# A change to a kernel

A Trainium2 kernel in raw Bass for eight cores. Each change is traced through the code before it is run; then its result is given, and at the end why.

## The inputs

From the reference program:

~~~python
D_MODEL = 1024
BATCH = 8
SEQ = 2048
DEPTH = 2
GRID_W = 64
CTX_LEN = 256
N_HEADS = 8
HEAD_DIM = 64
ATTN_W = N_HEADS * HEAD_DIM
CONV_W = 512
CONV_K = 3
NA_ROWS = 8
NA_COLS = 16
D_FF = 2816
N_EXPERTS = 8
TOP_K = 2
N_DENSE = (DEPTH + 1) // 2
N_MOE = DEPTH // 2
PROJ_W = 3 * ATTN_W + 3 * CONV_W
EPS = 1e-6
NEG_INF = -1e30
kernel_name = "hybrid_natten_shortconv_moe_dit_block"
def setup_inputs(seed: int = 0) -> dict:
    key = jax.random.key(seed)
    ks = jax.random.split(key, 26)
    f32 = jnp.float32
    D = D_MODEL
    def nrm(k, shape, scale):
        return jax.random.normal(k, shape, f32) * scale
    return {
        "x": nrm(ks[0], (BATCH, SEQ, D), 1.0),
        "c": nrm(ks[1], (BATCH, D), 1.0),
        "ctx": nrm(ks[2], (BATCH, CTX_LEN, D), 1.0),
        "c_ctx": nrm(ks[3], (D,), 1.0),
        "w_ada": nrm(ks[4], (DEPTH, D, 6 * D), 0.5 * D ** -0.5),
        "b_ada": nrm(ks[5], (DEPTH, 6 * D), 0.02),
        "norm_mix": 1.0 + nrm(ks[6], (DEPTH, D), 0.02),
        "norm_ffn": 1.0 + nrm(ks[7], (DEPTH, D), 0.02),
        "w_in": nrm(ks[8], (DEPTH, D, PROJ_W), D ** -0.5),
        "w_conv": nrm(ks[9], (DEPTH, CONV_K, CONV_W), CONV_K ** -0.5),
        "rpb": nrm(ks[10], (DEPTH, N_HEADS, 2 * NA_ROWS - 1, 2 * NA_COLS - 1), 0.2),
        "w_attn_out": nrm(ks[11], (DEPTH, ATTN_W, D), ATTN_W ** -0.5),
        "w_conv_out": nrm(ks[12], (DEPTH, CONV_W, D), CONV_W ** -0.5),
        "w_gate": nrm(ks[13], (DEPTH, D, 2 * D), D ** -0.5),
        "b_gate": nrm(ks[14], (DEPTH, 2 * D), 0.02),
        "w_out": nrm(ks[15], (DEPTH, D, D), D ** -0.5),
        "w_ffn_gate": nrm(ks[16], (N_DENSE, D, D_FF), D ** -0.5),
        "w_ffn_up": nrm(ks[17], (N_DENSE, D, D_FF), D ** -0.5),
        "w_ffn_down": nrm(ks[18], (N_DENSE, D_FF, D), D_FF ** -0.5),
        "w_router": nrm(ks[19], (N_MOE, D, N_EXPERTS), D ** -0.5),
        "w_exp_gate": nrm(ks[20], (N_MOE, N_EXPERTS, D, D_FF), D ** -0.5),
        "w_exp_up": nrm(ks[21], (N_MOE, N_EXPERTS, D, D_FF), D ** -0.5),
        "w_exp_down": nrm(ks[22], (N_MOE, N_EXPERTS, D_FF, D), D_FF ** -0.5),
        "norm_final": 1.0 + nrm(ks[23], (D,), 0.02),
    }
~~~

## The kernel

This version passes the check below. Parts that the changes do not touch are left out, as marked.

~~~python
from contextlib import ExitStack
import numpy as np
import concourse.bass as bass
import concourse.mybir as mybir
from concourse.bass_utils import run_bass_kernel_spmd
F32 = mybir.dt.float32
BF16 = mybir.dt.bfloat16
I32 = mybir.dt.int32
AF = mybir.ActivationFunctionType
ALU = mybir.AluOpType
AX = mybir.AxisListType
D = 1024
S_LAT = 2048
L_CTX = 256
T_ALL = S_LAT + L_CTX
DFF = 2816
NE = 8
NV = 304
TILES = [(0, 512), (512, 512), (1024, 512), (1536, 512), (2048, 256)]
GROUPS = [(0, 4), (4, 4), (8, 4), (12, 4), (16, 3), (19, 3)]
NEG = -1e30
BT = 128
NB = 39
NSA, NSB = 15, 3
# ... lines 25 to 28 left out
for _n, _w in (("wdesc", 8), ("thr", 16), ("bio", NB), ("sio", NS), ("pio", 1), ("seg", 128), ("iq", 128), ("tk", 32), ("ust", 128)):
    RC[_n] = (_o, _w)
    _o += _w
NRC = _o
# ... lines 33 to 38 stand in the diff
        self.name = name
        self.w = None
        self.r = []
class Chan:
# ... lines 43 to 46 left out
class Eng:
# ... lines 48 to 60 left out
    def sync_for(self, reads, writes, own=False):
        for b in reads:
            if b.w is not None:
                ch, cnt = b.w
                if ch is self.chan and self.is_pe:
                    continue
                self._wait(ch, cnt)
        for b in writes:
            if b.w is not None:
                ch, cnt = b.w
                if ch is not self.chan:
                    self._wait(ch, cnt)
            for ch, cnt in b.r:
                if ch is not self.chan or own:
                    self._wait(ch, cnt)
# ... lines 76 to 87 left out
    def op(self, fn, reads=(), writes=(), own=False):
        self.sync_for(reads, writes, own)
        ins = fn(self.eng)
        ins.then_inc(self.chan.sem, 1)
        self.chan.count += 1
        self._mark((self.chan, self.chan.count), reads, writes)
        return ins
# ... lines 95 to 98 left out
    def gather(self, chan, out, in_, idx, rows, reads=(), writes=()):
# ... lines 100 to 106 left out
    def scatter_add(self, chan, out, in_, idx, rows, reads=(), writes=()):
# ... lines 108 to 118 left out
    def dma(self, chan, out, in_, reads=(), writes=()):
        self.sync_for(reads, writes)
        ins = self.eng.dma_start(out=out, in_=in_)
        ins.then_inc(chan.sem, 16)
        chan.count += 16
        self._mark((chan, chan.count), reads, writes)
        return ins
# ... lines 126 to 134 left out
        self.sp = Eng(self, "sp", nc.sync)
# ... lines 136 to 149 left out
        self.lo = 16512
# ... lines 151 to 177 left out
        for _ in range(n):
# ... lines 179 to 189 left out
class Ring:
# ... lines 191 to 207 left out
    def get(self, j, ahead=None):
        upto = min(len(self.jobs), j + (self.n if ahead is None else ahead))
        while self.emitted < upto:
            i = self.emitted
            s = i % self.n
            for (off, a, b, src) in self.jobs[i]:
                dst = self.t[s][:, off:off + b] if a == 0 else self.view(s, off, a, b)
                self.q.dma(self.c[s], dst, src, writes=[self.b[s]])
# ... lines 216 to 218 left out
def build():
    nc = bass.Bass("TRN2", target_bir_lowering=False)
    def din(name, shape):
        return nc.dram_tensor(name, shape, F32, kind="ExternalInput").ap()
    xT_d = din("xT", [D, S_LAT])
# ... lines 224 to 231 stand in the diff
    wmix_d = din("wmix", [2, 19, 128, 3072])
    wffn_d = din("wffn", [8, 3, 128, 3072])
    wea_d = din("wea", [NE * NSA * 128, 4096])
    web_d = din("web", [NE * NSB * 128, 2048])
    rc_d = din("rc", [128, NRC])
    out_d = nc.dram_tensor("out", [S_LAT, D], F32, kind="ExternalOutput").ap()
    wa_d = nc.dram_tensor("wa16", [NE * NSA * 128, 4096], BF16).ap()
    wb_d = nc.dram_tensor("wb16", [NE * NSB * 128, 2048], BF16).ap()
    hs_d = nc.dram_tensor("hs", [S_LAT, D], BF16).ap()
    xk_d = nc.dram_tensor("xtok", [S_LAT + 128, D], F32).ap()
    with ExitStack() as ctx:
        fw = FW(nc, ctx)
        pe, act, dve, pool, sp = fw.pe, fw.act, fw.dve, fw.pool, fw.sp
        def sbt(stack, name, shape, dt):
            return fw.arena.take(stack, "s_" + name, shape, dt)
        def sbh(stack, name, shape, dt):
            return fw.arena.take(stack, "s_" + name, shape, dt, hi=True)
        xT = sbh(ctx, "xT", [128, 8, T_ALL], F32)
# ... lines 250 to 252 left out
        def hv(k, ti):
            t0, N = TILES[ti]
# ... lines 255 to 260 left out
        identb = sbt(ctx, "identb", [128, 128], BF16)
# ... lines 262 to 274 left out
        b_vecs, b_mod, b_amod, b_cond = Buf("vecs"), Buf("mod"), Buf("amod"), Buf("cond")
        b_const = Buf("const")
        b_idn = Buf("idn")
# ... lines 278 to 281 left out
        psbig = ctx.enter_context(nc.psum_tensor("psbig", [128, 3072], F32))
        banks = [psbig[:, i * 512:(i + 1) * 512] for i in range(6)]
        bbank = [Buf(f"pb{i}") for i in range(6)]
        ptb = [ctx.enter_context(nc.psum_tensor(f"ptb{i}", [128, 1024], BF16)) for i in range(2)]
        bptb = [Buf(f"ptb{i}") for i in range(2)]
        bank_i = [0]
        nb_mod = [5]
# ... lines 289 to 326 left out
        b_vecs.w = (ch_misc, ch_misc.count)
        b_idn.w = (ch_idb, ch_idb.count)
# ... lines 329 to 331 left out
        def load_xt(t):
            t0, N = TILES[t]
# ... lines 334 to 340 left out
        def mod_finish(l, pm, bpm, m0, m1, n):
            o0 = l * 96 + m0 * 2
            w_ = (m1 - m0) * 2
            dve.op(lambda e: e.tensor_tensor(out=modsb[:, o0:o0 + w_], in0=pm[:, m0 * 2:m1 * 2], in1=vecs[:, 16 + o0:16 + o0 + w_], op=ALU.add),
                   reads=[bpm, b_vecs], writes=[b_modl[l]])
            idx = 1 if n == 0 else 4
            no = (208 if n == 0 else 224) + l * 8
            for w in range(2):
                dve.op(lambda e: e.scalar_tensor_tensor(out=am4[:, l, n, :, w], in0=mod4[:, l, idx, :, w], scalar=1.0,
                                                        in1=vecs[:, no:no + 8], op0=ALU.add, op1=ALU.mult),
                       reads=[b_modl[l], b_vecs], writes=[b_amodl[l]])
        r1off = fw.arena.lo
        sbt(ctx, "xstg1", [128, 1024], F32)
        def mod1_gen(ring1):
            pm, bpm = banks[5], bbank[5]
            for i in range(80):
                l, m = (0, 16 + i) if i < 32 else (1, i - 32)
                s, bs = ring1.get(i)
                slab = ring1.view(s, 0, 8, 128)
                o = m * 2
                for k in range(8):
                    pe.op(lambda e: e.matmul(pm[:, o:o + 2], lhsT=slab[:, k, :], rhs=condS[:, 2 * k:2 * k + 2],
                                             start=(k == 0), stop=(k == 7)),
                          reads=[bs, b_cond], writes=[bpm])
                if i == 31:
                    mod_finish(0, pm, bpm, 16, 48, 1)
# ... lines 367 to 522 left out
        for l in range(2):
# ... lines 524 to 530 left out
            if not last:
                mix_jobs(ring, l, tl_q)
                with ExitStack() as ps:
# ... lines 534 to 540 left out
                    sp._wait(wr0.c[1], 16)
                    load_xt(2)
                    sp._wait(wr0.c[3], 16)
# ... lines 544 to 546 left out
                    pm, bpm = banks[4], bbank[4]
                    for m in range(16):
                        s, bs = wr0.get(m // 4)
# ... lines 550 to 555 left out
                    mod_finish(0, pm, bpm, 0, 16, 0)
                    for e_ in (act, dve, pool, sp):
                        e_._wait(pe.chan, pe.chan.count)
            with ExitStack() as mix:
                fw.arena.take(mix, f"s_mixpad{l}x", [128, 6144], BF16)
                halves = [[t for t in tl_q if t < 2], [t for t in tl_q if t >= 2]]
                wo_groups = WO_GROUPS
                yaT = sbt(mix, f"yaT{l}", [128, 4, S_LAT if last else T_ALL], BF16)
                bya = [Buf(f"ya{j}") for j in range(4)]
# ... lines 565 to 708 stand in the diff
                        for m in range(80):
                            ring1.add([(0, 0, 1024, wada1_d[m])])
# ... lines 711 to 716 stand in the diff
                            if hp == 0:
                                gn.to(9 * (ti + 2))
                            if ti in tl_q:
                                p_, bp_ = nb()
# ... lines 721 to 735 stand in the diff
                            nc4 = N // 128
                            for c in range(nc4):
                                for k in range(8):
# ... lines 739 to 760 stand in the diff
                    fw.barrier()
                with ExitStack() as cm:
                    ycT = sbt(cm, f"ycT{l}", [128, 4, S_LAT if last else T_ALL], BF16)
                    byc = [[Buf(f"yc{j}_{t}") for t in range(5)] for j in range(4)]
                    nb_mod[0] = 6
                    with ExitStack() as cv:
                        z = sbt(cv, f"z{l}", [128, S_LAT if last else T_ALL], F32)
# ... lines 768 to 790 stand in the diff
                            cast(1 if last else 2)
                            w_bg, w_cg, w_u = ring.view(s, 0, 8, 128), ring.view(s, 1024, 8, 128), ring.view(s, 2048, 8, 128)
                            for ti in tl_q:
                                t0, N = TILES[ti]
                                pss = []
                                for wv in (w_bg, w_cg, w_u):
                                    p_, bp_ = nb()
                                    for k in range(8):
                                        pe.op(lambda e: e.matmul(p_[:, :N], lhsT=wv[:, k, :], rhs=hv(k, ti),
                                                                 start=(k == 0), stop=(k == 7)),
                                              reads=[bs, bh[k][ti]], writes=[bp_])
                                    pss.append((p_, bp_))
                                act.op(lambda e: e.activation(out=bgs[:, t0:t0 + N], in_=pss[0][0][:, :N], func=AF.Copy),
                                       reads=[pss[0][1]], writes=[bbgs[ti]])
                                cc = t1[ci % 2]
                                bcc = bt1[ci % 2]
# ... lines 807 to 818 stand in the diff
                        jb = 8
                        g5 = None
                        for hi, hf in enumerate(halves):
                            if hi == 1:
                                nb_mod[0] = 5
                                bank_i[0] = 0
                                g5 = tok_norm(range(12), L) if last else norm_mod(l, 1, halves[0])
                                if last:
                                    woE = sbt(mg, "woE", [128, 2048], BF16)
# ... lines 828 to 831 left out
                            for m in range(8):
                                s, bs = ring.get(jb)
# ... lines 834 to 838 left out
                                for ti in hf:
                                    t0, N = TILES[ti]
                                    for half, (w_g, w_y, ysrc, bysrc) in enumerate(((w_g1, w_a, yaT, bya), (w_g2, w_c, ycT, byc))):
# ... lines 842 to 849 left out
                                        act.op(lambda e: e.activation(out=t1[half][:, :N], in_=pg[:, :N], func=AF.Sigmoid,
                                                                      bias=vcol(248 + l * 16 + half * 8 + m), scale=1.0),
# ... lines 852 to 999 left out
        nb_mod[0] = 5
        bank_i[0] = 0
# ... lines 1002 to 1013 left out
        qb = [scr[:, 704 + i * 32:704 + (i + 1) * 32] for i in range(4)]
# ... lines 1015 to 1019 left out
        def vop(fn, reads=(), writes=None):
# ... lines 1021 to 1161 left out
        def stage_gu(s):
            b, q = divmod(s, 6)
            N = 512 if q < 5 else 256
# ... lines 1165 to 1178 left out
        def stage_t(s):
            b, q = divmod(s, 6)
            m = 4 if q < 5 else 2
            x = s % 2
            n = tp[0] % 2
            tp[0] += 1
            for i in range(m):
                pe.op(lambda e: e.transpose(out=ptb[n][:, i * 128:(i + 1) * 128], in_=actb[x][:, i * 128:(i + 1) * 128], identity=identb[:]),
                      reads=[b_ab[x], b_idn], writes=[bptb[n]])
            act.op(lambda e: e.activation(out=act_t[x][:, 0:m * 128], in_=ptb[n][:, 0:m * 128], func=AF.Copy), reads=[bptb[n]], writes=[b_at[x]])
        def stage_d(s):
            b, q = divmod(s, 6)
            m = 4 if q < 5 else 2
            x = s % 2
            j = slabs(q)[2]
            for h in range(2):
                for i in range(m):
                    pe.op(lambda e: e.matmul(accs[h][:, :], lhsT=act_t[x][:, i * 128:(i + 1) * 128], rhs=W[j][:, i * 1024 + h * 512:i * 1024 + (h + 1) * 512],
                                             start=(q == 0 and i == 0), stop=(q == 5 and i == m - 1)),
                          reads=[b_at[x], bW[j]], writes=[b_acc[h]])
                if q == 5:
                    dve.op(lambda e: e.scalar_tensor_tensor(out=yst[b % 2][:, h * 512:(h + 1) * 512], in0=accs[h][:, :], scalar=L["wsl"][:, b:b + 1],
                                                            in1=g2b[:, h * 512:(h + 1) * 512], op0=ALU.mult, op1=ALU.mult),
                           reads=[b_acc[h], L["babc"], L["bwsl"]], writes=[b_ys[b % 2]])
# ... lines 1203 to 1240 left out
        for c in range(16):
            i4, i2 = c % 4, c % 2
# ... lines 1243 to 1251 left out
            sp.dma(ch_out[i4], out_d[c * 128:(c + 1) * 128, :], ob[i4][:], reads=[b_ob[i4]])
        for c in ch_out:
            sp._wait(c, c.count)
        fw.barrier()
    return nc
def _fm(v):
    v = np.asarray(v, np.float32)
    return np.ascontiguousarray(v.reshape(-1, 128).T)
def _prep_shared(inp):
# ... lines 1261 to 1279 stand in the diff
    wa = wa.reshape(2, 8, 128, 12, 512).transpose(0, 3, 2, 1, 4)
    sh["wada"] = np.ascontiguousarray(wa.reshape(2, 12, 128, 4096)[0, 0:4])
    wam = f(inp["w_ada"]).reshape(2, 8, 128, 48, 128).transpose(0, 3, 2, 1, 4).reshape(2, 48, 128, 1024)
    sh["wadaM"] = np.ascontiguousarray(np.concatenate([wam[0, 16:], wam[1]], axis=0))
    rc = np.zeros((128, NRC), np.float32)
    def put(n, v):
        o, w = RC[n]
        rc[:, o:o + w] = np.broadcast_to(v, (128, w))
    put("ust", np.triu(np.ones((128, 128), np.float32), 1))
# ... lines 1289 to 1293 left out
    put("tk", np.tile(np.arange(16), 2)[None] * 128.0 + np.arange(128)[:, None] + 1.0)
    put("pio", np.arange(128)[:, None])
    put("seg", np.tile((np.arange(16) > 0), 8)[None])
# ... lines 1297 to 1303 left out
        for hp in range(4):
# ... lines 1305 to 1313 left out
        for gi, (m0, cnt) in enumerate(WO_GROUPS):
# ... lines 1315 to 1318 left out
        for gi, (j0, G) in enumerate(GR):
# ... lines 1320 to 1341 left out
def _prep_vecs(inp, b):
    v = np.zeros((128, NV), np.float32)
    c = _fm(inp["c"][b])
    cc = _fm(inp["c_ctx"])
    v[:, 0:16] = np.stack([c, cc], axis=2).reshape(128, 16)
    for l in range(2):
        ba = _fm(inp["b_ada"][l])
        v[:, 16 + l * 96:16 + (l + 1) * 96] = np.stack([ba, ba], axis=2).reshape(128, 96)
        v[:, 208 + l * 8:216 + l * 8] = _fm(inp["norm_mix"][l])
        v[:, 224 + l * 8:232 + l * 8] = _fm(inp["norm_ffn"][l])
        v[:, 248 + l * 16:264 + l * 16] = _fm(inp["b_gate"][l])
        wc = np.asarray(inp["w_conv"][l], np.float32)
        for tap in range(3):
# ... lines 1355 to 1360 stand in the diff
    cx = np.asarray(inp["ctx"], np.float32)
# ... lines 1362 to 1368 stand in the diff
    return maps
def kernel(**inputs):
    nc = build()
# ... lines 1372 to 1375 stand in the diff
~~~

## The check

Each version is built for the chip and then run in the instruction-level simulator with its race detector on. The run must end, and the outputs must be finite and agree with the reference within bounds. A version can fail by a data race, a semaphore race, a deadlock, NaN or inf, wrong values, a read of memory that it has not written, or a refusal by the build. The simulator fills memory that was never written with NaN and refuses most reads of bytes that still belong to an earlier tile.

## Change 1, to the kernel above

~~~diff
--- before.py
+++ after.py
@@ -33,6 +33,11 @@
 NRCS = NRC - 128
 GR = [(0, 3), (3, 3), (6, 3), (9, 3), (12, 3), (15, 3), (18, 2), (20, 2)]
 WO_GROUPS = [(0, 2), (2, 3), (5, 3)]
+COLK = [(0, 2)] + [(c - 1, 3) for c in range(1, 7)] + [(6, 2)]
+BOFF = {("L", 0): (0, 2, 192), ("I", 0): (384, 3, 192), ("R", 0): (960, 2, 192),
+        ("L", 1): (1344, 2, 128), ("I", 1): (1600, 3, 128), ("R", 1): (1984, 2, 128)}
+NBI = 2240
+RTG = [(0, 2), (1, 1), (1, 2), (0, 3)]
 class Buf:
     __slots__ = ("name", "w", "r")
     def __init__(self, name=""):
@@ -224,8 +229,8 @@
     ctxT_d = din("ctxT", [D, L_CTX])
     vecs_d = din("vecs", [128, NV])
     ident_d = din("ident", [128, 128])
-    mask_d = din("mask", [128, 15 * 64])
-    bias_d = din("biasT", [2, 128, 4 * 15 * 64])
+    mask_d = din("mask", [128, NBI])
+    bias_d = din("biasT", [2, 4, 128, NBI])
     wr_d = din("wr", [128, 64])
     wada_d = din("wada", [4, 128, 4096])
     wada1_d = din("wadaM", [80, 128, 1024])
@@ -565,144 +570,159 @@
                 with ExitStack() as at:
                     qT = sbt(at, f"qT{l}", [128, T_ALL], BF16)
                     kT = sbt(at, f"kT{l}", [128, T_ALL], BF16)
-                    Vt = sbt(at, f"Vt{l}", [128, 18, 128], BF16)
-                    biasf = sbt(at, f"biasf{l}", [128, 960], F32)
-                    biasb = sbt(at, f"biasb{l}", [128, 960], BF16)
-                    maskt = sbt(at, f"mask{l}", [128, 64], F32)
-                    Pb = [sbt(at, f"Pb{l}_{i}", [128, 832], BF16) for i in range(3)]
-                    PTs = [sbt(at, f"PTs{l}_{i}", [128, 7 * 128], BF16) for i in range(2)]
+                    Vt = sbt(at, f"Vt{l}", [128, 34, 130], BF16)
+                    biasb = sbt(at, f"biasb{l}", [128, NBI], BF16)
+                    maskt = sbt(at, f"mask{l}", [128, NBI], BF16)
+                    Pb = [sbt(at, f"Pb{l}_{i}", [128, 640], BF16) for i in range(3)]
+                    PTs = [sbt(at, f"PTs{l}_{i}", [128, 640], BF16) for i in range(2)]
+                    Ob = [sbt(at, f"Ob{l}_{i}", [128, 128], BF16) for i in range(2)]
+                    bmk = sbt(at, f"bmk{l}", [128, 128], BF16)
+                    ist = sbt(at, f"ist{l}", [128, 64], BF16)
                     nmx = [sbt(at, f"nmx{l}_{i}", [128, 1], F32) for i in range(3)]
-                    rsum = [sbt(at, f"rsum{l}_{i}", [128, 1], F32) for i in range(3)]
-                    rinv = [sbt(at, f"rinv{l}_{i}", [128, 1], F32) for i in range(3)]
+                    rinv = [sbt(at, f"rinv{l}_{i}", [128, 1], F32) for i in range(2)]
                     bq = [Buf(f"q{t}") for t in range(5)]
                     bk = [Buf(f"k{t}") for t in range(5)]
-                    bV = [Buf(f"V{t}") for t in range(5)]
-                    bbiasf, bbiasb = Buf("biasf"), Buf("biasb")
-                    bmask = Buf("mask")
+                    bV = [Buf(f"V{t}") for t in range(3)]
+                    bbiasb, bmask, bbmk = Buf("biasb"), Buf("mask"), Buf("bmk")
                     bPb = [Buf(f"Pb{i}") for i in range(3)]
                     bPTs = [Buf("PTs0"), Buf("PTs1")]
-                    bst = [Buf(f"st{i}") for i in range(3)]
-                    bO = [Buf("O0"), Buf("O1")]
+                    bnm = [Buf(f"nm{i}") for i in range(3)]
+                    bri, bOb = [[Buf(f"{n}{i}") for i in range(2)] for n in ("ri", "Ob")]
                     ch_b = fw.chan(f"c_bias{l}")
                     ch_m = fw.chan(f"c_mask{l}")
-                    sp.dma(ch_m, maskt[:], mask_d[:, 0:64], writes=[bmask])
-                    for i in range(3):
-                        dve.op(lambda e: e.memset(Pb[i][:, 0:64], 0.0), writes=[bPb[i]])
+                    pool.dma(ch_m, maskt[:], mask_d, writes=[bmask])
+                    dve.op(lambda e: e.memset(Vt[:, :, 128:130], 1.0), writes=bV)
+                    dve.op(lambda e: e.memset(bmk[:], 0.0), writes=[bbmk])
+                    for i in range(2):
+                        dve.op(lambda e: e.memset(bmk[i * 64:(i + 1) * 64, i * 64:(i + 1) * 64], 1.0), reads=[bbmk], writes=[bbmk])
+                    dve.op(lambda e: e.tensor_tensor(out=ist[:], in0=identb[:, 0:64], in1=identb[:, 64:128], op=ALU.add),
+                           reads=[b_idn], writes=[bbmk])
+                    kL = kT[:, 0:S_LAT].rearrange("p (c s x) -> p c s x", c=8, s=4)
                     def attn_units(hp, units):
-                        yaj = yaT[:, hp, :]
                         nU = len(units)
+                        def wid(u):
+                            rt, cb = units[u]
+                            return 0 if rt is None else COLK[cb][1]
                         def S_of(u):
                             i = u % 2
-                            return psbig[:, i * 1024:i * 1024 + 768], [bbank[2 * i], bbank[2 * i + 1]]
-                        def O_of(u):
-                            i = u % 2
-                            return psbig[:, 4 * 512 + i * 128:4 * 512 + (i + 1) * 128], bO[i]
-                        def lo_of(u):
-                            return 0 if units[u][1] is not None else 512
-                        def chunks_of(u):
-                            q0, rsr = units[u]
-                            ch = []
-                            if rsr is not None:
-                                if rsr % 2 == 0:
-                                    for jn in range(4):
-                                        ch.append((64 + jn * 128, 128, rsr // 2 + jn))
-                                else:
-                                    for jn in range(4):
-                                        ch.append((jn * 128, 128, (rsr - 1) // 2 + jn))
-                                    ch.append((512, 64, (rsr - 1) // 2 + 4))
-                            ch.append((576, 128, 16))
-                            ch.append((704, 128, 17))
-                            return ch
+                            n = wid(u) * 128
+                            o = i * 1024
+                            bs = [bbank[2 * i], bbank[2 * i + 1]] if n else [bbank[2 * i + 1]]
+                            return o + 512 - n, n, bs
                         def stage_a(u):
-                            q0, rsr = units[u]
-                            S, bS = S_of(u)
-                            qti = q0 // 512
-                            if rsr is not None:
-                                k0 = rsr * 64
-                                o = rsr - q0 // 64
-                                ktis = sorted(set([k0 // 512, (k0 + 511) // 512]))
+                            rt, cb = units[u]
+                            o, n, _ = S_of(u)
+                            b0, b1 = bbank[2 * (u % 2)], bbank[2 * (u % 2) + 1]
+                            if rt is not None:
+                                w0, nc_ = COLK[cb]
+                                q0 = rt * 512 + cb * 64
+                                p0, st = RTG[rt]
+                                qb, kb = bq[0:4], bk[0:4]
                                 for par in range(2):
                                     pp = slice(par * 64, par * 64 + 64)
-                                    pe.op(lambda e: e.matmul(S[pp, 0:512], lhsT=qT[pp, q0:q0 + 64], rhs=kT[pp, k0:k0 + 512],
-                                                             start=True, stop=False, skip_group_check=True),
-                                          reads=[bq[qti]] + [bk[t] for t in ktis], writes=[bS[0]])
-                                pe.op(lambda e: e.matmul(S[:, 0:512], lhsT=identb[:], rhs=biasb[:, (o + 7) * 64:(o + 15) * 64],
+                                    pe.op(lambda e: e.matmul(psbig[pp, o:o + n].rearrange("p (c g x) -> p c g x", c=nc_, g=2), lhsT=qT[pp, q0:q0 + 64],
+                                                             rhs=kL[pp, w0:w0 + nc_, p0:p0 + st + 1:st, :], start=True, stop=False, skip_group_check=True),
+                                          reads=qb + kb, writes=[b0])
+                                kind = "L" if cb == 0 else ("R" if cb == 7 else "I")
+                                bo, _, w = BOFF[(kind, 1 if rt == 3 else 0)]
+                                z0 = 64 if rt == 1 else 0
+                                bv = biasb[:, bo:bo + nc_ * w].rearrange("p (c x) -> p c x", x=w)[:, :, z0:z0 + 128]
+                                pe.op(lambda e: e.matmul(psbig[:, o:o + n].rearrange("p (c x) -> p c x", x=128), lhsT=identb[:], rhs=bv,
                                                          start=False, stop=True, skip_group_check=True),
-                                      reads=[b_idn, bbiasb], writes=[bS[0]])
+                                      reads=[b_idn, bbiasb], writes=[b0])
+                            else:
+                                q0 = S_LAT + cb * 64
+                                qb = [bq[4]]
                             for par in range(2):
                                 pp = slice(par * 64, par * 64 + 64)
-                                pe.op(lambda e: e.matmul(S[pp, 512:768], lhsT=qT[pp, q0:q0 + 64], rhs=kT[pp, S_LAT:T_ALL],
+                                pe.op(lambda e: e.matmul(psbig[pp, o + n:o + n + 256], lhsT=qT[pp, q0:q0 + 64], rhs=kT[pp, S_LAT:T_ALL],
                                                          start=True, stop=True, skip_group_check=True),
-                                      reads=[bq[qti], bk[4]], writes=[bS[1]])
+                                      reads=qb + [bk[4]], writes=[b1])
                         def stage_max(u):
-                            S, bS = S_of(u)
-                            lo = lo_of(u)
-                            i3 = u % 3
-                            dve.op(lambda e: e.tensor_reduce(out=nmx[i3][:], in_=S[:, lo:768], axis=AX.X, op=ALU.max, negate=True),
-                                   reads=bS, writes=[bst[i3]])
+                            o, n, bS = S_of(u)
+                            dve.op(lambda e: e.tensor_reduce(out=nmx[u % 3][:], in_=psbig[:, o:o + n + 256], axis=AX.X, op=ALU.max, negate=True),
+                                   reads=bS, writes=[bnm[u % 3]])
                         def stage_exp(u):
-                            S, bS = S_of(u)
-                            lo = lo_of(u)
-                            i3 = u % 3
-                            act.op(lambda e: e.activation(out=Pb[i3][:, 64 + lo:832], in_=S[:, lo:768], func=AF.Exp,
-                                                          bias=nmx[i3][:], scale=1.0, accum_out=rsum[i3][:]),
-                                   reads=bS + [bst[i3]], writes=[bPb[i3], bst[i3]])
-                        def stage_norm(u):
-                            lo = lo_of(u)
-                            i3 = u % 3
-                            dve.op(lambda e: e.reciprocal(out=rinv[i3][:], in_=rsum[i3][:]), reads=[bst[i3]], writes=[bst[i3]])
-                            dve.op(lambda e: e.tensor_scalar(out=Pb[i3][:, 64 + lo:832], in0=Pb[i3][:, 64 + lo:832], scalar1=rinv[i3][:],
-                                                             scalar2=None, op0=ALU.mult),
-                                   reads=[bPb[i3], bst[i3]], writes=[bPb[i3]])
-                        def stage_c(u):
-                            i3 = u % 3
-                            i2 = u % 2
-                            pt, bpt = ptb[i2], bptb[i2]
-                            for jn, (c0, wd_, vt) in enumerate(chunks_of(u)):
-                                pe.op(lambda e: e.transpose(out=pt[0:wd_, jn * 128:(jn + 1) * 128], in_=Pb[i3][:, c0:c0 + wd_], identity=identb[:]),
-                                      reads=[bPb[i3], b_idn], writes=[bpt])
+                            o, n, bS = S_of(u)
+                            act.op(lambda e: e.activation(out=Pb[u % 3][:, 0:n + 256], in_=psbig[:, o:o + n + 256], func=AF.Exp,
+                                                          bias=nmx[u % 3][:], scale=1.0),
+                                   reads=bS + [bnm[u % 3]], writes=[bPb[u % 3]])
+                        def stage_t(u):
+                            pt, bpt = ptb[u % 2], bptb[u % 2]
+                            for j in range(wid(u) + 2):
+                                pe.op(lambda e: e.transpose(out=pt[:, j * 128:(j + 1) * 128], in_=Pb[u % 3][:, j * 128:(j + 1) * 128], identity=identb[:]),
+                                      reads=[bPb[u % 3], b_idn], writes=[bpt])
                         def stage_ptcopy(u):
-                            i2 = u % 2
-                            n = len(chunks_of(u))
-                            dve.op(lambda e: e.tensor_copy(out=PTs[i2][:, 0:n * 128], in_=ptb[i2][:, 0:n * 128]),
-                                   reads=[bptb[i2]], writes=[bPTs[i2]])
+                            n = (wid(u) + 2) * 128
+                            pt, bpt = ptb[u % 2], bptb[u % 2]
+                            if u % 4:
+                                act.op(lambda e: e.activation(out=PTs[u % 2][:, 0:n], in_=pt[:, 0:n], func=AF.Copy), reads=[bpt], writes=[bPTs[u % 2]])
+                            else:
+                                dve.op(lambda e: e.tensor_copy(out=PTs[u % 2][:, 0:n], in_=pt[:, 0:n]), reads=[bpt], writes=[bPTs[u % 2]])
+                        def O_of(u):
+                            o = 2048 + (u % 2) * 192
+                            return psbig[:, o:o + 129], bbank[4]
                         def stage_d(u):
-                            i2 = u % 2
+                            rt, cb = units[u]
                             O, bo = O_of(u)
-                            ch = chunks_of(u)
-                            n = len(ch)
-                            for jn, (c0, wd_, vt) in enumerate(ch):
-                                pe.op(lambda e: e.matmul(O, lhsT=Vt[0:wd_, vt, :], rhs=PTs[i2][0:wd_, jn * 128:(jn + 1) * 128],
-                                                         start=(jn == 0), stop=(jn == n - 1), skip_group_check=True),
-                                      reads=[bPTs[i2], bV[min(vt // 4, 4)]], writes=[bo, bbank[4]])
-                        def stage_ocopy(u):
-                            q0, rsr = units[u]
+                            vts = ([rt * 8 + COLK[cb][0] + j for j in range(COLK[cb][1])] if rt is not None else []) + [32, 33]
+                            for j, vt in enumerate(vts):
+                                pe.op(lambda e: e.matmul(O, lhsT=PTs[u % 2][:, j * 128:(j + 1) * 128], rhs=Vt[:, vt, 0:129],
+                                                         start=(j == 0), stop=(j == len(vts) - 1), skip_group_check=True),
+                                      reads=[bPTs[u % 2]] + bV, writes=[bo])
+                        def stage_o(u):
                             O, bo = O_of(u)
-                            act.op(lambda e: e.activation(out=yaj[0:64, q0:q0 + 64], in_=O[0:64, 0:64], func=AF.Copy),
-                                   reads=[bo, bbank[4]], writes=[bya[hp]])
-                            act.op(lambda e: e.activation(out=yaj[64:128, q0:q0 + 64], in_=O[64:128, 64:128], func=AF.Copy),
-                                   reads=[bo, bbank[4]], writes=[bya[hp]])
-                        for s in range(-3, nU + 1):
+                            i = u % 2
+                            dve.op(lambda e: e.reciprocal(out=rinv[i][:], in_=O[:, 128:129]), reads=[bo], writes=[bri[i]])
+                            dve.op(lambda e: e.scalar_tensor_tensor(out=Ob[i][:], in0=O[:, 0:128], scalar=rinv[i][:], in1=bmk[:], op0=ALU.mult, op1=ALU.mult),
+                                   reads=[bo, bri[i], bbmk], writes=[bOb[i]])
+                        def stage_ot(u):
+                            rt, cb = units[u]
+                            i = u % 2
+                            g = u // 4
+                            c0 = 2688 + (u % 4) * 64
+                            pe.op(lambda e: e.matmul(psbig[:, c0:c0 + 64], lhsT=Ob[i][:], rhs=ist[:], start=True, stop=True, skip_group_check=True),
+                                  reads=[bOb[i], bbmk], writes=[bbank[5]])
+                            if u % 4 == 3:
+                                src = psbig[:, 2688:2944]
+                                if rt is None:
+                                    act.op(lambda e: e.activation(out=yaT[:, hp, S_LAT:T_ALL], in_=src, func=AF.Copy), reads=[bbank[5]], writes=[bya[hp]])
+                                else:
+                                    s3 = src.rearrange("p (c x) -> p c x", c=4)
+                                    def put(gr, x0, x1, y0):
+                                        d0 = (gr // 2) * 1024 + (g % 2) * 512
+                                        dst = yaT[:, hp, d0:d0 + 512].rearrange("p (c x) -> p c x", c=4)
+                                        y = (gr % 2) * 64 + y0
+                                        act.op(lambda e: e.activation(out=dst[:, :, y:y + x1 - x0], in_=s3[:, :, x0:x1], func=AF.Copy),
+                                               reads=[bbank[5]], writes=[bya[hp]])
+                                    if rt % 2 == 0:
+                                        put(rt, 0, 64, 32)
+                                    else:
+                                        put(rt, 0, 32, 32)
+                                        put((rt + 1) % 4, 32, 64, 0)
+                        for s in range(-3, nU + 3):
                             if hp or s >= 0:
                                 pump(gmod1, 1)
                             if s % 5 == 1:
                                 cast()
                             if 0 <= s < nU:
-                                stage_c(s)
+                                stage_t(s)
+                            if 0 <= s - 2 < nU:
+                                stage_o(s - 2)
                             if 0 <= s + 2 < nU:
                                 stage_max(s + 2)
-                            if 0 <= s - 1 < nU:
-                                stage_ocopy(s - 1)
+                            if 0 <= s < nU and s % 4:
+                                stage_ptcopy(s)
                             if 0 <= s + 2 < nU:
                                 stage_exp(s + 2)
-                            if 0 <= s < nU:
+                            if 0 <= s < nU and s % 4 == 0:
                                 stage_ptcopy(s)
                             if 0 <= s + 3 < nU:
                                 stage_a(s + 3)
-                            if 0 <= s + 1 < nU:
-                                stage_norm(s + 1)
-                            if 0 <= s < nU:
-                                stage_d(s)
+                            if 0 <= s - 1 < nU:
+                                stage_d(s - 1)
+                            if 0 <= s - 2 < nU:
+                                stage_ot(s - 2)
                     gmod1 = None
                     if l == 0:
                         ring1 = Ring(fw, at, "rwa1_", 4, 8 * 128, pool, dt=BF16)
@@ -711,6 +731,7 @@
                         gmod1 = mod1_gen(ring1)
                     for hp in range(4):
                         s, bs = ring.get(hp)
+                        pool.dma(ch_b, biasb[:], bias_d[l, hp], writes=[bbiasb])
                         w_q, w_k, w_v = ring.view(s, 0, 8, 128), ring.view(s, 1024, 8, 128), ring.view(s, 2048, 8, 128)
                         for ti in tl_all:
                             t0, N = TILES[ti]
@@ -721,15 +742,29 @@
                                 for k in range(8):
                                     pe.op(lambda e: e.matmul(p_[:, :N], lhsT=w_q[:, k, :], rhs=hv(k, ti), start=(k == 0), stop=(k == 7)),
                                           reads=[bs, bh[k][ti]], writes=[bp_])
-                                act.op(lambda e: e.activation(out=qT[:, t0:t0 + N], in_=p_[:, :N], func=AF.Copy, scale=0.125),
-                                       reads=[bp_], writes=[bq[ti]])
+                                if ti == 4:
+                                    act.op(lambda e: e.activation(out=qT[:, t0:t0 + N], in_=p_[:, :N], func=AF.Copy, scale=0.125),
+                                           reads=[bp_], writes=[bq[ti]])
+                                else:
+                                    p3 = p_[:, :].rearrange("p (c x) -> p c x", c=4)
+                                    pr_, h_ = ti // 2, ti % 2
+                                    for rt, x0, x1, y0 in ((2 * pr_, 32, 96, 0), (2 * pr_ + 1, 96, 128, 0), ((2 * pr_ + 3) % 4, 0, 32, 32)):
+                                        q0 = rt * 512 + h_ * 256
+                                        dst = qT[:, q0:q0 + 256].rearrange("p (c x) -> p c x", c=4)
+                                        act.op(lambda e: e.activation(out=dst[:, :, y0:y0 + x1 - x0], in_=p3[:, :, x0:x1], func=AF.Copy, scale=0.125),
+                                               reads=[bp_], writes=[bq[ti]])
                             if hp == 0:
                                 gn.pump(4)
                             p_, bp_ = nb()
                             for k in range(8):
                                 pe.op(lambda e: e.matmul(p_[:, :N], lhsT=w_k[:, k, :], rhs=hv(k, ti), start=(k == 0), stop=(k == 7)),
                                       reads=[bs, bh[k][ti]], writes=[bp_])
-                            dve.op(lambda e: e.tensor_copy(out=kT[:, t0:t0 + N], in_=p_[:, :N]), reads=[bp_], writes=[bk[ti]])
+                            pr_, h_ = ti // 2, ti % 2
+                            if ti == 4:
+                                dve.op(lambda e: e.tensor_copy(out=kT[:, t0:t0 + N], in_=p_[:, :N]), reads=[bp_], writes=[bk[ti]])
+                            else:
+                                dve.op(lambda e: e.tensor_copy(out=kL[:, h_ * 4:h_ * 4 + 4, pr_:pr_ + 3:2, :], in_=p_[:, :].rearrange("p (c g x) -> p c g x", c=4, g=2)),
+                                       reads=[bp_], writes=[bk[ti]])
                             if hp == 0:
                                 gn.pump(4)
                             p_, bp_ = nb()
@@ -739,22 +774,23 @@
                                     pe.op(lambda e: e.matmul(p_[:, c * 128:(c + 1) * 128], lhsT=hv(k, ti)[:, c * 128:(c + 1) * 128],
                                                              rhs=w_v[:, k, :], start=(k == 0), stop=(k == 7)),
                                           reads=[bs, bh[k][ti]], writes=[bp_])
-                            act.op(lambda e: e.activation(out=Vt[:, ti * 4:ti * 4 + nc4, :],
+                            v0 = 32 if ti == 4 else pr_ * 16 + h_ * 4
+                            act.op(lambda e: e.activation(out=Vt[:, v0:v0 + nc4, 0:128],
                                                           in_=p_[:, :N].rearrange("p (a b) -> p a b", a=nc4), func=AF.Copy),
-                                   reads=[bp_], writes=[bV[ti]])
+                                   reads=[bp_], writes=[bV[pr_]])
+                            if ti in (1, 3):
+                                for half in range(2):
+                                    d0 = 8 if half != pr_ else 24
+                                    hs_ = slice(half * 64, half * 64 + 64)
+                                    dve.op(lambda e: e.tensor_copy(out=Vt[hs_, d0:d0 + 8, 0:128], in_=Vt[hs_, pr_ * 16:pr_ * 16 + 8, 0:128]),
+                                           reads=[bV[pr_]], writes=[bV[pr_]])
                         if hp == 0:
                             gn.drain()
-                        sp.dma(ch_b, biasf[:], bias_d[l][:, hp * 960:(hp + 1) * 960], writes=[bbiasf])
-                        for dr in range(15):
-                            dve.op(lambda e: e.tensor_tensor(out=biasb[:, dr * 64:(dr + 1) * 64], in0=biasf[:, dr * 64:(dr + 1) * 64],
-                                                             in1=maskt[:], op=ALU.add),
-                                   reads=[bbiasf, bmask], writes=[bbiasb])
-                        units = []
-                        for r in range(32):
-                            units.append((r * 64, min(max(r - 4, 0), 24)))
+                        dve.op(lambda e: e.tensor_tensor(out=biasb[:], in0=biasb[:], in1=maskt[:], op=ALU.add),
+                               reads=[bbiasb, bmask], writes=[bbiasb])
+                        units = [(rt, cb) for rt in range(4) for cb in range(8)]
                         if not last:
-                            for cq in range(4):
-                                units.append((S_LAT + cq * 64, None))
+                            units += [(None, cq) for cq in range(4)]
                         attn_units(hp, units)
                     if gmod1 is not None:
                         drain(gmod1)
@@ -768,23 +804,34 @@
                         yt = sbt(cv, f"yt{l}", [128, S_LAT if last else T_ALL], F32)
                         bgs = sbt(cv, f"bgs{l}", [128, S_LAT if last else T_ALL], BF16)
                         bz, byt, bbgs = [[Buf(f"{n}{t}") for t in range(5)] for n in ("z", "yt", "bgs")]
-                        def conv(j, ti):
-                            t0, N = TILES[ti]
-                            a, b = t0, t0 + N
+                        def nv(ap, ti):
+                            if ti == 4:
+                                return ap[:, S_LAT:T_ALL]
+                            h_ = ti % 2
+                            v = ap[:, (ti // 2) * 1024:(ti // 2) * 1024 + 1024].rearrange("p (q c x) -> p c q x", c=8, x=8)
+                            return v[:, h_ * 4:h_ * 4 + 4, :, :]
+                        def pv(ap, ti):
+                            return ap if ti == 4 else ap.rearrange("p (c q x) -> p c q x", c=4, x=8)
+                        def conv(j, tis):
+                            a = TILES[tis[0]][0]
+                            b = TILES[tis[-1]][0] + TILES[tis[-1]][1]
                             w0, w1, w2 = [vcol(280 + l * 12 + tap * 4 + j) for tap in range(3)]
-                            lo = a + 1 if ti in (0, 4) else a
-                            hi_ = b - 1 if ti in (3, 4) else b
-                            zr = [bz[t] for t in range(max(0, ti - 1), min(4, ti + 1) + 1)]
+                            lo = a + 1 if tis[0] in (0, 4) else a
+                            hi_ = b - 1 if tis[-1] in (3, 4) else b
+                            zr = [bz[4]] if tis[0] == 4 else bz[0:4]
+                            yb = byt[tis[0]]
                             dve.op(lambda e: e.tensor_scalar(out=yt[:, a:b], in0=z[:, a:b], scalar1=w1, scalar2=None, op0=ALU.mult),
-                                   reads=zr + [b_vecs], writes=[byt[ti]])
+                                   reads=zr + [b_vecs], writes=[yb])
                             dve.op(lambda e: e.scalar_tensor_tensor(out=yt[:, lo:b], in0=z[:, lo - 1:b - 1], scalar=w0, in1=yt[:, lo:b],
                                                                     op0=ALU.mult, op1=ALU.add),
-                                   reads=zr + [byt[ti]], writes=[byt[ti]])
+                                   reads=zr + [yb], writes=[yb])
                             dve.op(lambda e: e.scalar_tensor_tensor(out=yt[:, a:hi_], in0=z[:, a + 1:hi_ + 1], scalar=w2, in1=yt[:, a:hi_],
                                                                     op0=ALU.mult, op1=ALU.add),
-                                   reads=zr + [byt[ti]], writes=[byt[ti]])
-                            dve.op(lambda e: e.tensor_tensor(out=ycT[:, j, a:b], in0=bgs[:, a:b], in1=yt[:, a:b], op=ALU.mult),
-                                   reads=[bbgs[ti], byt[ti]], writes=[byc[j][ti]])
+                                   reads=zr + [yb], writes=[yb])
+                            for t in tis:
+                                t0, N = TILES[t]
+                                dve.op(lambda e: e.tensor_tensor(out=pv(ycT[:, j, t0:t0 + N], t), in0=pv(bgs[:, t0:t0 + N], t), in1=nv(yt, t), op=ALU.mult),
+                                       reads=[bbgs[t], yb], writes=[byc[j][t]])
                         ci = 0
                         for j in range(4):
                             s, bs = ring.get(4 + j)
@@ -807,12 +854,14 @@
                                 ci += 1
                                 act.op(lambda e: e.activation(out=cc[:, :N], in_=pss[1][0][:, :N], func=AF.Copy),
                                        reads=[pss[1][1]], writes=[bcc])
-                                dve.op(lambda e: e.tensor_tensor(out=z[:, t0:t0 + N], in0=cc[:, :N], in1=pss[2][0][:, :N], op=ALU.mult),
+                                dve.op(lambda e: e.tensor_tensor(out=nv(z, ti), in0=pv(cc[:, :N], ti), in1=pv(pss[2][0][:, :N], ti), op=ALU.mult),
                                        reads=[bcc, pss[2][1]], writes=[bz[ti]])
-                                if ti in (1, 2, 3):
-                                    conv(j, ti - 1)
-                                if ti in (3, 4):
-                                    conv(j, ti)
+                                if ti == 2:
+                                    conv(j, [0, 1])
+                                if ti == 3:
+                                    conv(j, [2, 3])
+                                if ti == 4:
+                                    conv(j, [4])
                         fw.barrier()
                     with ExitStack() as mg:
                         mergedT = sbt(mg, f"mrg{l}", [128, 8, 1024 if last else 1280], BF16)
@@ -1261,19 +1310,31 @@
     f = lambda a: np.ascontiguousarray(np.asarray(a, np.float32))
     sh = {}
     sh["ident"] = np.eye(128, dtype=np.float32)
-    qc = np.arange(64)
-    cs = np.clip(qc - 8, 0, 48)
-    kc = np.arange(64)
-    inwin = (kc[None, :] >= cs[:, None]) & (kc[None, :] < cs[:, None] + 16)
-    m = np.where(inwin, np.float32(0.0), np.float32(NEG)).astype(np.float32)
-    m = np.broadcast_to(m[None, :, None, :], (2, 64, 15, 64)).reshape(128, 15 * 64)
-    sh["mask"] = np.ascontiguousarray(m)
     rpb = f(inp["rpb"])
-    dc = np.clip(kc[None, :] - qc[:, None], -15, 15) + 15
-    g = rpb[:, :, :, dc]
-    g = g.reshape(2, 4, 2, 15, 64, 64)
-    g = g.transpose(0, 2, 4, 1, 3, 5)
-    sh["biasT"] = np.ascontiguousarray(g.reshape(2, 128, 4 * 15 * 64))
+    mask = np.zeros((128, NBI), np.float32)
+    bias = np.zeros((2, 4, 128, NBI), np.float32)
+    for (kind, edge), (o, ncb, w) in BOFF.items():
+        cb = {"L": 0, "I": 2, "R": 7}[kind]
+        w0 = COLK[cb][0]
+        rr, cq = np.arange(64) // 8, np.arange(64) % 8
+        rt = 3 if edge else 0
+        qr = (8 * rt + 4 + rr) % 32
+        qcol = 8 * cb + cq
+        gs = (0, 3) if edge else ((0, 1, 0) if w == 192 else (0, 1))
+        for c in range(ncb):
+            for gi, g in enumerate(gs):
+                kr, kcol = 8 * g + rr, 8 * (w0 + c) + cq
+                rs_ = np.clip(qr - 4, 0, 24)
+                cs_ = np.clip(qcol - 8, 0, 48)
+                ok = ((kr[None] >= rs_[:, None]) & (kr[None] < rs_[:, None] + 8) & (kcol[None] >= cs_[:, None]) & (kcol[None] < cs_[:, None] + 16))
+                dr = np.clip(kr[None] - qr[:, None], -7, 7) + 7
+                dc = np.clip(kcol[None] - qcol[:, None], -15, 15) + 15
+                a = o + c * w + gi * 64
+                mask[:, a:a + 64] = np.tile(np.where(ok, np.float32(0.0), np.float32(NEG)), (2, 1))
+                g_ = rpb[:, :, dr, dc].reshape(2, 4, 2, 64, 64)
+                bias[:, :, :, a:a + 64] = g_.reshape(2, 4, 128, 64)
+    sh["mask"] = mask
+    sh["biasT"] = bias
     wr = f(inp["w_router"])[0]
     sh["wr"] = np.ascontiguousarray(wr.reshape(8, 128, 8).transpose(1, 0, 2).reshape(128, 64))
     wa = f(inp["w_ada"])
@@ -1355,6 +1416,7 @@
             v[:, 280 + l * 12 + tap * 4:280 + l * 12 + tap * 4 + 4] = _fm(wc[tap])
     v[:, 240:248] = _fm(inp["norm_final"])
     return v
+PERM = np.arange(S_LAT).reshape(2, 2, 8, 8, 8).transpose(0, 3, 1, 2, 4).reshape(-1)
 def make_in_maps(inp):
     sh = _prep_shared(inp)
     x = np.asarray(inp["x"], np.float32)
@@ -1362,7 +1424,7 @@
     maps = []
     for b in range(8):
         d = dict(sh)
-        d["xT"] = np.ascontiguousarray(x[b].T)
+        d["xT"] = np.ascontiguousarray(x[b][PERM].T)
         d["ctxT"] = np.ascontiguousarray(cx[b].T)
         d["vecs"] = _prep_vecs(inp, b)
         maps.append(d)
@@ -1372,4 +1434,6 @@
     maps = make_in_maps(inputs)
     res = run_bass_kernel_spmd(nc, maps, core_ids=list(range(8)))
     out = np.stack([r["out"] for r in res.results], axis=0)
-    return out.astype(np.float32)
+    res_ = np.empty_like(out)
+    res_[:, PERM] = out
+    return res_.astype(np.float32)
~~~

### Trace

1. The diff, hunk by hunk.
- Constants `COLK`, `BOFF`, `NBI = 2240`, `RTG`.
- `mask_d` becomes [128, 2240], `bias_d` [2, 4, 128, 2240].
- Attention tiles: `Vt` [128, 34, 130], bf16 `biasb` and `maskt`, new `Ob`, `bmk`, `ist`; Bufs `bnm`, `bri`, `bOb`, `bbmk`; `bO` goes. Scores at `psbig` columns `o:o+n+256`, `O` in bank 4, `stage_ot` at columns 2688 to 2944. New stage order.
- The bias load moves to `pool.dma` on `ch_b`.
- `qT`, `kL`, `Vt` are written through permuted views; DVE copies fill `Vt` 8:16 and 24:32.
- `conv` takes tile lists, with views `nv`, `pv`.
- Host: new mask and bias, `PERM` on input and output.

2. Space per partition, attention scope. `Vt` 4608 to 8840 bytes; `biasf` plus `biasb` 5760 to 4480; `maskt` 256 to 4480; `Pb` 4992 to 3840; `PTs` 3584 to 2560; `Ob`, `bmk`, `ist` add 896. Net about +5.9 KB. The arena limit and the other tiles are left out, so the total cannot be formed.

3. Are the DMAs legal? Both cast fp32 to bf16 and both issue from `pool`. The Trainium skill, "DMA: Bandwidth & Descriptors", ties casting DMAs to the GpSimd queue, so the engine is right. The hp=1 load has `writes=[bbiasb]` and waits on the PE readers and the DVE add of hp=0. One DMA at a time is in flight on `ch_b`, as the add waits on it before the next load can issue.

4. Same-engine ordering in `sync_for`. A read waits on the last writer even on the same engine (except PE). A write skips a same-engine writer (`if ch is not self.chan`) and same-engine readers unless `own`. New DVE neighbours:
- `memset(bmk[:], 0.0)` then the block memsets: these carry `reads=[bbmk]`, so each waits.
- `ist` write: `writes=[bbmk]`, different bytes from `bmk`; its count lies above the memsets on the DVE channel, so a waiter on `bbmk` covers them.
- `memset(Vt[:, :, 128:130])` against ACT writes of columns 0:128: disjoint, and ordered by `bV`. `stage_d` reads all of `bV`; `bV[0]` and `bV[1]` last carry later DVE copies, which covers the memset count.
- `rinv[i]` write at unit u+2 after the DVE read at unit u: between them, `stage_o(u+1)` waits on its own reciprocal, a later DVE count. Closed. `Ob[i]` waits on the PE reader through `bOb`.
- `nmx`: writer DVE, reader ACT, Buf `bnm`; the rewrite waits on the ACT read.

5. Score banks. u=1, cb=1: n=384, o=1024+512-384=1152, local scores 1152:1536 (bank 2), context 1536:1792 (bank 3). u=0, cb=0: n=256, 256:512 and 512:768. Context units: n=0, bank `2i+1` only. Each matmul stays in one bank. The two `par` matmuls use `start=True` on different quadrants; the bias matmul adds with `start=False` on columns whose bits they set. `stage_a(s+3)` shares parity with unit s+1, whose max and exp were emitted in trip s-1; the write waits on them. `stage_exp` reads `bnm`, so ACT follows DVE on the bank.

6. `ptb` readers alternate between ACT and DVE, one per unit, and the next transpose waits on `bptb`. `PTs[u%2]`: u=2 is ACT, u=4 DVE; the write waits on the previous writer and on `stage_d(u-2)`, emitted in trip u-1. Closed.

7. Bank 4. `O` spans 2048:2177 and 2240:2369, both under `bbank[4]`. In trip s, `stage_o(s-2)` precedes `stage_d(s-1)`, which waits on those DVE reads. Its `start=True` clears bits only; group s-2 ended earlier. `stage_o` has one PSUM tensor input and an SBUF scalar. Legal.

8. Bank 5. `banks[5]` is `psbig[:, 2560:3072]`. `mod1_gen` takes `pm, bpm = banks[5], bbank[5]` and writes `pm[:, o:o+2]`, o=2m, m up to 47: columns 2560:2656. `stage_ot` writes 2688:2944, disjoint columns of the same bank. Does a `start=True` in `stage_ot` break an accumulation? The Trainium skill, "PSUM — Partial Sum Buffer", states that it clears the bits of the whole bank but no data. The eight k matmuls of one i are emitted together; the position of the `yield` is left out, the printed lines show none inside the k loop. Finished columns are only read by `mod_finish`. The values survive.

9. Two readers of bank 5. `mod_finish` at i=31 is a DVE read with `reads=[bpm, b_vecs]`. The `put` copies are ACT reads with `reads=[bbank[5]]`. Reads do not wait on reads, but a PE write between them orders them. With one i per pump: hp=0 pumps for s=0 to 38 (nU=36, `range(-3, 39)`), so i=31 falls at s=31. The pump emits PE writes for i=31, which wait on all earlier ACT reads, then the DVE read. `stage_ot(29)` later in that trip is a PE write waiting on that read. The next ACT read comes with u=31 at s=33, behind PE. Ordered. For the end, i=79 falls in hp=1 at s=37 (39+40); that trip's pump writes first, and `stage_ot(35)` writes before its ACT copy. The lines after i=79 are left out.

10. Layouts. `PERM` orders tokens as (row half, column block c of 8, row group g of 2, row, column). Tile ti holds half ti//2, blocks 4·(ti%2) onward, 128 tokens each.
- `qT` region rt: rt=0 takes x 32:96, rows 4 to 11; rt=1 takes rows 12 to 15 (pr_=0) at y 0 and rows 16 to 19 (pr_=1, (2+3)%4=1) at y 32; rt=3 takes rows 28 to 31 and rows 0 to 3. This equals `qr = (8*rt+4+rr) % 32`. All 2048 columns are written.
- `kL` slots: pr_=0 gives s 0, 2 for groups G0, G1; pr_=1 gives s 1, 3 for G2, G3.

11. `RTG` as slots `p0:p0+st+1:st`: rt=0 slots 0, 2 = G0, G1; rt=1 slots 1, 2 = G2, G1; rt=2 slots 1, 3 = G2, G3; rt=3 slots 0, 3 = G0, G3. Windows: row 4 needs rows 0 to 7, row 11 rows 7 to 14, inside G0, G1. Bias `gs=(0,1,0)`: rt=1 takes `z0=64`, giving (upper, lower) = (G2, G1). Matches. rt=2 rows 20 to 27 start at 16 to 23, unclipped. Edge: `gs=(0,3)`.

12. `Vt`: rt=1 reads 8:16 and needs partitions 0:64 = G2, 64:128 = G1. ti=1: half 0, d0=24 (G0 low); half 1, d0=8 (G1 high). ti=3: half 0, d0=8 (G2 low); half 1, d0=24 (G3 high). Correct, and source and destination are disjoint.

13. Columns: cb=2, query 16 to 23, windows 8 to 30, blocks 1 to 3; cb=1 and cb=6 reach starts 0 and 47 without clipping, so "I" holds. cb=0 blocks 0, 1; cb=7 blocks 6, 7. Output: `Ob` is masked block-diagonal, `ist` is the stacked identity, giving [head·dim, query]. `put(rt,0,64,32)` for rt=0 writes y 32:96; rt=1 writes 96:128 and y 0:32 of half 1; rt=3 wraps to half 0. `g%2` selects the four blocks. Inverse of step 10.

14. Conv. `nv` views natural (q=row·, c, x): index q·64+c·8+x, q of 16 rows, matching `pv` (c, q, x). `conv(j,[0,1])` reads z[1024], written by ti=2 before it. `yt` uses `byt[0]`, `byt[2]`, `byt[4]`; rewrites of `yt` and `z` at j+1 are same-engine, with self-waiting DVE ops between. `bgs` rewrite waits on `bbgs`.

15. Forecast. No printed line gives a certain fault. The riskiest new access is bank 5 shared with `mod1_gen`, closed by `writes=[bbank[5]]` on every PE write. Open risks are the 5.9 KB growth and the multi-dimensional matmul operands, neither decided by printed lines. A pass is the most likely result.

Verdict before the run: it passes the check (chance of passing: 62 in 100).

### Result

The version passed the check.

## Why change 1 passed

A near version failed with a data race:

~~~text
PsumBankConflict: PSUM bank conflict (core 0): DVE READ(psbig) and the earlier PE WRITE(psbig) both use PSUM bank 4, partitions 0-31, and nothing orders them: the earlier instruction is PE instruction #469 and engine DVE is only synchronized with PE instructions through #446.
Prior Instruction I-1048 :  PE Matmult out=[dt.float32@psbig_set+2240:[[3072, 128], [1, 129]]] in=[dt.bfloat16@s_Vt0_274_set+4290:[[4420, 128], [1, 129]], dt.bfloat16@s_PTs0_1_281_set+512:[[640, 128], [1, 128]]] start_tensor_calc=False stop_tensor_calc=True tile_size=(128, 128) tile_position=(0, 0)  update:S[s_pe]++1
[cut]
~~~

From that version to this one (the hunks that bear on the fault; 4 others are left out):

~~~diff
--- before.py
+++ after.py
@@ -358,5 +358,5 @@
         sbt(ctx, "xstg1", [128, 1024], F32)
         def mod1_gen(ring1):
-            pm, bpm = banks[4][:, 384:480], Buf("pmod")
+            pm, bpm = banks[5], bbank[5]
             for i in range(80):
                 l, m = (0, 16 + i) if i < 32 else (1, i - 32)
@@ -588,6 +588,5 @@
                     bPTs = [Buf("PTs0"), Buf("PTs1")]
                     bnm = [Buf(f"nm{i}") for i in range(3)]
-                    bri, bOb, bO = [[Buf(f"{n}{i}") for i in range(2)] for n in ("ri", "Ob", "O")]
-                    bOT = [Buf("OT0"), Buf("OT1")]
+                    bri, bOb = [[Buf(f"{n}{i}") for i in range(2)] for n in ("ri", "Ob")]
                     ch_b = fw.chan(f"c_bias{l}")
                     ch_m = fw.chan(f"c_mask{l}")
@@ -663,5 +662,5 @@
                         def O_of(u):
                             o = 2048 + (u % 2) * 192
-                            return psbig[:, o:o + 129], bO[u % 2]
+                            return psbig[:, o:o + 129], bbank[4]
                         def stage_d(u):
                             rt, cb = units[u]
~~~

The tightest place is PSUM bank 4. Both `O` slots lie in it, at `psbig` columns 2048:2177 and 2240:2369. The Trainium skill, "PSUM — Partial Sum Buffer", gives the rule: two engines on one bank and quadrant collide even at disjoint columns, so the guard goes by bank. The message applies the same rule.

`return psbig[:, o:o + 129], bbank[4]` keeps it right. `stage_d(s - 1)` waits on the DVE reads of `stage_o(s - 2)`, and each `stage_o` waits on the bank's last PE write. The kernel before the change had the same guard in `writes=[bo, bbank[4]]`.

The near version returned `bO[u % 2]`, one Buf per slot. The message's PE write is at +2240, an odd unit. It reads `Vt` at 4290 = 33·130 and `PTs` at 512, the fifth and last matmul of `stage_d`. The DVE read is not printed; it is likely `stage_o(0)` on the even slot. The gap 469 − 446 = 23 fits the PE work emitted after `stage_d(0)`: 8 pumped matmuls, 5 transposes, 5 of `stage_a(5)`, 5 of `stage_d(1)`.

That version also put `mod1_gen` in `banks[4][:, 384:480]` under `Buf("pmod")`, a second unguarded writer of the bank (not run alone). Here it uses `banks[5], bbank[5]`. On a chip the skill page reports wrong reads for such overlaps; not run.

The trace in hindsight. One clause of step 6 is false, without effect on the verdict: the copies out of `ptb` do not alternate one per unit. `if u % 4:` sends three units of four to ACT, so `ptb[1]` and `PTs[1]` see ACT alone, and there the write skips its same-engine previous writer; the wait on `stage_d(u-2)` still orders it. Step 7 decided it: both `O` slots stand under `bbank[4]`, so `stage_d(s-1)` waits on `stage_o(s-2)`. Step 15 ranked bank 5 as the riskiest access, while the near version failed first on bank 4; the trace had closed both.

Steps 2, 8 and 9 rested on left-out lines: the arena limit, the position of the `yield`, and the lines after i=79. The guess of one i per pump in step 9 fits the gap of 23 PE instructions in the message, likely.

The pass settles both open doubts of step 15 for the build and the simulator: the growth of about 5.9 KB fits, and the multi-dimensional matmul operands are accepted.

To carry over. When a raw Bass change packs two alternating slots into one PSUM bank, convert each slot's columns to a bank number and check that every PE writer and every DVE or ACT reader of that bank names one shared Buf. A Buf per slot leaves a write to one slot unordered against a read of the other.
